# A change to a kernel

A Trainium2 kernel in Tile. Each change is traced through the code before it is run; then its result is given, and at the end why.

## The inputs

From the reference program:

~~~python
D_MODEL = 1024
BATCH = 1
SEQ = 2048
DEPTH = 1
MIX_WIDTH = D_MODEL
ATTN_WIDTH = MIX_WIDTH // 2
HEAD_DIM = 64
N_HEADS = ATTN_WIDTH // HEAD_DIM
SSM_WIDTH = MIX_WIDTH - ATTN_WIDTH
SSM_GROUP = 16
N_SSM_GROUPS = SSM_WIDTH // SSM_GROUP
STATE_DIM = 64
Q_BLOCK = 128
D_FF = ((8 * D_MODEL // 3 + 127) // 128) * 128
CONV_WIDTH = 3
IN_COLS = 3 * ATTN_WIDTH + N_HEADS + SSM_WIDTH
N_MOD = 6
EPS = 1e-6
NEG_INF = -1e30
kernel_name = "fox_s5_hymba_convffn_adaln"
_drawn_inputs = setup_inputs
def setup_inputs(seed: int = 0) -> dict:
    key = jax.random.key(seed)
    ks = jax.random.split(key, 26)
    f32 = jnp.float32
    nrm = lambda k, shp, s: jax.random.normal(k, shp, f32) * s
    L, D, G, P, C = DEPTH, D_MODEL, N_SSM_GROUPS, STATE_DIM, SSM_GROUP
    a_im_base = math.pi * jnp.arange(P, dtype=f32)
    return {
        "x": nrm(ks[0], (BATCH, SEQ, D), 1.0),
        "c": nrm(ks[1], (BATCH, D), 1.0),
        "w_ada": nrm(ks[2], (L, D, N_MOD * D), 0.5 * D ** -0.5),
        "b_ada": nrm(ks[3], (L, N_MOD * D), 0.02),
        "g_mix": 1.0 + nrm(ks[4], (L, D), 0.02),
        "w_in": nrm(ks[5], (L, D, IN_COLS), D ** -0.5),
        "b_fgate": 3.0 + nrm(ks[6], (L, N_HEADS), 0.5),
        "a_re": -0.5 + nrm(ks[7], (L, G, P), 0.01),
        "a_im": a_im_base + nrm(ks[8], (L, G, P), 0.01),
        "log_dt": jax.random.uniform(ks[9], (L, G), f32, math.log(1e-3), math.log(1e-1)),
        "ssm_b_re": nrm(ks[10], (L, G, P, C), (2 * C) ** -0.5),
        "ssm_b_im": nrm(ks[11], (L, G, P, C), (2 * C) ** -0.5),
        "ssm_c_re": nrm(ks[12], (L, G, C, P), (2 * P) ** -0.5),
        "ssm_c_im": nrm(ks[13], (L, G, C, P), (2 * P) ** -0.5),
        "d_skip": nrm(ks[14], (L, G, C), 1.0),
        "w_glu": nrm(ks[15], (L, G, C, C), C ** -0.5),
        "b_glu": nrm(ks[16], (L, G, C), 0.02),
        "g_attn_out": 1.0 + nrm(ks[17], (L, ATTN_WIDTH), 0.02),
        "g_ssm_out": 1.0 + nrm(ks[18], (L, SSM_WIDTH), 0.02),
        "w_out": nrm(ks[19], (L, MIX_WIDTH, D), MIX_WIDTH ** -0.5),
        "g_ffn": 1.0 + nrm(ks[20], (L, D), 0.02),
        "w_up": nrm(ks[21], (L, D, 2 * D_FF), D ** -0.5),
        "conv_w": nrm(ks[22], (L, CONV_WIDTH, D_FF), CONV_WIDTH ** -0.5),
        "conv_b": nrm(ks[23], (L, D_FF), 0.02),
        "w_down": nrm(ks[24], (L, D_FF, D), D_FF ** -0.5),
        "g_final": 1.0 + nrm(ks[25], (D,), 0.02),
    }
def setup_inputs(seed=0):
    import zlib
    import numpy as np
    out = dict(_drawn_inputs(seed))
    spreads = {}
    factors = {'g_mix': 8.0,
     'a_re': 64.0,
     'a_im': 27.464,
     'log_dt': 34.68,
     'ssm_b_re': 37.496,
     'ssm_b_im': 41.488,
     'ssm_c_re': 35.288,
     'ssm_c_im': 40.336,
     'b_glu': 8.0,
     'g_attn_out': 25.982,
     'g_ssm_out': 24.509,
     'g_ffn': 8.0,
     'conv_b': 23.362,
     'g_final': 7.878}
    for name, (base, spread) in spreads.items():
        noise = np.random.default_rng([zlib.crc32(name.encode()), seed]).standard_normal(out[name].shape)
        drawn = base * np.exp(spread * noise) if base else spread * noise
        out[name] = __import__('jax').numpy.asarray(drawn.astype(out[name].dtype))
    for name, factor in factors.items():
        out[name] = (out[name] * factor).astype(out[name].dtype)
    return out
~~~

## The kernel

This version passes the check below. Parts that the changes do not touch are left out, as marked.

~~~python
import itertools
import math
from contextlib import ExitStack, contextmanager
import numpy as np
import concourse.bass as bass
import concourse.tile as tile
from concourse import mybir
from concourse.masks import make_identity
from concourse._compat import with_exitstack
F32 = mybir.dt.float32
F32R = mybir.dt.float32r
BF16 = mybir.dt.bfloat16
# ... lines 13 to 16 left out
PSUM = bass.MemoryType.PSUM
DRAM = bass.MemoryType.DRAM
P = 128
S = 2048
D = 1024
KT = D // P
NB = 4
TB = S // NB
H = 8
NG = 32
NPAIR = NG // 2
DFF = 2816
# ... lines 29 to 35 left out
XB = 6
OPD = 0
RT = 1
# ... lines 39 to 56 left out
    for cc, (c0, n) in enumerate(((1024, 256), (1280, 256), (1536, 264), (1800, 256))):
# ... lines 58 to 60 left out
class Weights:
# ... lines 62 to 93 left out
    def get_kept(self, off, n):
# ... lines 95 to 104 left out
        self.nc.scalar.copy(hi[:, :n], raw[:, :n])
        return hi, lo
@with_exitstack
def hybrid_layer(ctx, tc, x, c_t, w_ada, b_col, gains, w_flat, bf_row, a_re, a_im, log_dt,
                 sb_re, sb_im, sc_re, sc_im, dskip, glu, bglu, conv, out):
    nc = tc.nc
    V, A, G, T, Q = nc.vector, nc.scalar, nc.gpsimd, nc.tensor, nc.sync
    const = ctx.enter_context(tc.tile_pool(name="const", bufs=1))
    wpool = ctx.enter_context(tc.tile_pool(name="w", bufs=2))
    small = ctx.enter_context(tc.tile_pool(name="small", bufs=4))
# ... lines 115 to 130 left out
    ones = const.tile([P, 1], F32, name="ones")
    G.memset(ones, 1.0)
# ... lines 133 to 146 left out
    bcol = const.tile([P, 48], F32, name="bcol")
    Q.dma_start(bcol, b_col)
    ct = const.tile([P, 8], F32, name="ct")
    Q.dma_start(ct, c_t)
    mod = {k: const.tile([P, 8], F32, name=f"mod_{k}") for k in ("gm", "sm", "tm", "gf", "sf", "tf")}
    ss_att = const.tile([P, 4 * NB], F32, name="ss_att")
    r_x = ct
# ... lines 154 to 164 left out
        V.tensor_scalar(out=i, in0=v.bitcast(I32), scalar1=1, scalar2=None, op0=ALU.logical_shift_right)
        V.tensor_scalar(out=i, in0=i, scalar1=-1.0, scalar2=RSQRT_MAGIC, op0=ALU.mult, op1=ALU.add)
# ... lines 167 to 175 left out
    sil = const.tile([P, 8], F32, name="sil")
    A.activation(sil, ct, AF.Tanh, scale=0.5)
    V.tensor_scalar(out=sil, in0=sil, scalar1=1.0, scalar2=0.5, op0=ALU.add, op1=ALU.mult)
    V.tensor_tensor(out=sil, in0=sil, in1=ct, op=ALU.mult)
    def dt(name, shape):
        return dram.tile(shape, F32, name=name)
    qb_d = [dt(f"qb{b}", [H, 2, 64, TB]) for b in range(NB)]
    kb_d = [dt(f"kb{b}", [H, 2, 64, TB]) for b in range(NB)]
    cum_d = dt("cum", [2, H, S])
    v_d = [dt(f"v{b}", [4, P, H, 2, 64]) for b in range(NB)]
    u_d = dt("u_d", [S, 512])
    att_d = [dt(f"att{b}", [4, P, TB]) for b in range(NB)]
    ssm_d = [dt(f"ssm{b}", [TB, 512]) for b in range(NB)]
# ... lines 189 to 194 stand in the diff
    vfu_slots, qk_slots, out_slots, up_slots, dn_slots = [], [], [], [], []
    for _, n, _, kn in _in_slots():
        vfu_slots.append((off, n * kn, n)); off += P * n * kn
    for _ in range(8):
        qk_slots.append((off, 1024)); off += P * 1024
    for _ in range(8):
        out_slots.append((off, 1024)); off += P * 1024
# ... lines 202 to 208 left out
    def opened(stack, name, **kw):
        return stack.enter_context(tc.tile_pool(name=name, reuse_waits="tile", **kw))
# ... lines 211 to 214 left out
    vq_psum = opened(vqp_ctx, "vq_ps", bufs=1, space=PSUM, side="right")
    in_ctx = ExitStack()
    qs_psum = in_ctx.enter_context(tc.tile_pool(name="qs_ps", bufs=1, space=PSUM))
    in_ps = in_ctx.enter_context(tc.tile_pool(name="in_ps", bufs=1, space=PSUM))
    xp = in_ctx.enter_context(tc.tile_pool(name="x", bufs=3))
    st = in_ctx.enter_context(tc.tile_pool(name="stage", bufs=2))
    def proj_ps():
        return in_ps.tile([P, 512], F32, name="proj_ps", tag="proj", bufs=4)
    def misc_ps():
        return in_ps.tile([P, 512], F32, name="misc_ps", tag="misc", bufs=1)
    def prep_ps():
        return in_ps.tile([P, 512], F32, name="prep_ps", tag="prep", bufs=1)
    def vq_ps():
        return vq_psum.tile([P, 512], F32, name="vq_ps", tag="vq", bufs=1)
    def pair_ps(pool):
        n = itertools.count()
        return lambda: vq_ps() if next(n) % 2 else pool.tile([P, 512], F32, name="qs_ps", tag="qs", bufs=1)
# ... lines 232 to 248 left out
    def ada_first(between):
        ps_fns = (vq_ps, lambda: qs_psum.tile([P, TB], F32, name="ada_ps", tag="qs", bufs=1))
        for hf in range(2):
            cols, js = slice(hf * TB, (hf + 1) * TB), slice(hf * 4, hf * 4 + 4)
            ps = ps_fns[hf]()
            for k in range(KT):
                nm = "h_lo" if hf == 0 else "h_hi"
                wt = hp.tile([P, TB], F32, name="wada", tag=nm, bufs=9)
# ... lines 257 to 270 stand in the diff
            wt = xp.tile([P, D], F32, name="wada", tag="xt", bufs=XB)
            Q.dma_start(wt, w_ada[sec, k])
            if k == 0:
                E.tensor_scalar(out=acc, in0=wt, scalar1=sil[:, 0:1], scalar2=None, op0=ALU.mult)
            else:
                E.scalar_tensor_tensor(out=acc, in0=wt, scalar=sil[:, k : k + 1], in1=acc, op0=ALU.mult, op1=ALU.add)
        return acc
    def ada_col(acc, ps_fn, sec, dst, j0=0, n=8):
        ps = ps_fn()
        for j in range(n):
            T.matmul(ps[:, j : j + 1], lhsT=acc[:, j * P : (j + 1) * P], rhs=ones[:, 0:1], start=True, stop=True)
        c0 = sec * 8 + j0
        V.tensor_tensor(out=dst, in0=ps[:, 0:n], in1=bcol[:, c0 : c0 + n], op=ALU.add)
    def fold_gain(dst, g0):
        V.scalar_tensor_tensor(out=dst, in0=dst, scalar=1.0, in1=gain[:, g0 : g0 + 8], op0=ALU.add, op1=ALU.mult)
    sq_pool = [xp]
    def sum_squares(acc, first, src, cols, eng, tmp=None):
        if first:
            A.activation(acc[:, cols], src, AF.Square)
        else:
            sq = sq_pool[-1].tile([P, TB], F32, name="sq", tag="sq", bufs=2)[:, cols] if tmp is None else tmp
            A.activation(sq, src, AF.Square)
            eng.tensor_tensor(out=acc[:, cols], in0=acc[:, cols], in1=sq, op=ALU.add)
    def sq_acc():
        return sq_pool[-1].tile([P, TB], F32, name="sq_acc", tag="sq_acc", bufs=2)
    def token_sums(ps, acc, s0, n):
        for i in range(n):
            T.matmul(ps[:, i : i + 1], lhsT=acc[:, (s0 + i) * P : (s0 + i + 1) * P], rhs=ones[:, 0:1],
                     start=True, stop=True)
    def over_channels(ps, r, n):
        for i in range(n):
            T.transpose(ps[:, i * P : (i + 1) * P], r[:, i : i + 1].broadcast_to([P, P]), ident)
    def norm_sums(acc, ps_fn, late=False):
        ps = ps_fn()
        token_sums(ps, acc, 0, 4)
        return rsqrt_mean(ps[:, 0:4], 4, D, late)
    def norm_factor(acc, ps_fn, direct=False, late=False):
        return spread(norm_sums(acc, ps_fn, late), ps_fn, direct)
    def spread(r, ps_fn, direct=False):
        ps = ps_fn()
        over_channels(ps, r, 4)
        if direct:
            return ps
        rt = sq_pool[-1].tile([P, TB], F32, name="rt", tag="rt", bufs=RT)
        A.copy(rt, ps)
        return rt
    def h_parts():
        return [hp.tile([P, TB], F32R, name=f"h_{nm}", tag=f"h_{nm}", bufs=9) for nm in ("hi", "lo")]
    def split_h(f, shift=None, parts=None):
        hi, lo = parts or h_parts()
        if shift is None:
            A.copy(hi, f)
            V.tensor_tensor(out=lo, in0=f, in1=hi.bitcast(F32), op=ALU.subtract)
        else:
            A.activation(hi, f, AF.Identity, bias=shift)
            V.scalar_tensor_tensor(out=lo, in0=f, scalar=shift, in1=hi.bitcast(F32), op0=ALU.add, op1=ALU.subtract)
# ... lines 327 to 329 left out
    def modulate(rows, rt, scale, shift, keep=None):
        res = []
        for k in range(KT):
            f = h_f()
            V.scalar_tensor_tensor(out=f, in0=rows[k // 2][:, k % 2], scalar=scale[:, k : k + 1], in1=rt,
                                   op0=ALU.mult, op1=ALU.mult)
            if keep is not None:
                Q.dma_start(keep[k], f)
            res.append(split_h(f, shift[:, k : k + 1]))
        return res
    def load_x(b):
        rows, acc = [], sq_acc()
        for j in range(4):
            xt = xp.tile([P, 2, TB], F32, name="xt", tag="xt", bufs=XB)
            Q.dma_start(xt, x[b, j])
# ... lines 345 to 354 stand in the diff
        for k in range(KT):
            hi, lo = h_parts()
            f, sc = rows[k // 2][:, k % 2], mod["gm"][:, k : k + 1]
            A.activation(hi, f, AF.Copy, scale=sc)
            V.scalar_tensor_tensor(out=lo, in0=f, scalar=sc, in1=hi.bitcast(F32), op0=ALU.mult, op1=ALU.subtract)
            res.append((hi, lo))
        return res
    sm_hl = [st.tile([P, 8], F32R, name=f"sm_{nm}", bufs=1) for nm in ("hi", "lo")]
    bf2 = st.tile([P, H], F32, name="bf2", bufs=1)
    cmask = st.tile([P, 16], F32, name="cmask", bufs=1)
    V.reduce_max(out=cmask, in_=ident.rearrange("k (r c) -> k c r", r=8), axis=AX.X)
    def u_shifts(wu):
        A.copy(sm_hl[0], mod["sm"])
        V.tensor_tensor(out=sm_hl[1], in0=mod["sm"], in1=sm_hl[0].bitcast(F32), op=ALU.subtract)
        for cc in (2, 3):
# ... lines 370 to 372 left out
            for k in range(KT):
                wh, wl = (t[:, (k % 4) * n : (k % 4 + 1) * n] for t in sl[k // 4])
                lh, ll = (t[:, k : k + 1].broadcast_to([P, P]) for t in sm_hl)
                for j, (lt, rt) in enumerate(((lh, wh), (lh, wl), (ll, wh))):
                    T.matmul(ps[:, 0:n], lhsT=lt, rhs=rt, start=(k == 0 and j == 0), stop=(k == KT - 1 and j == 2))
            c0 = 8 if cc == 2 else 0
            if cc == 2:
                V.tensor_tensor(out=bf2, in0=ps[:, 0:8], in1=bf, op=ALU.add)
            t = st.tile([P, 256], F32, name="ust", tag="ust").rearrange("p (g c) -> p g c", c=16)
            V.tensor_tensor(out=t, in0=ps[:, c0 : c0 + 256].rearrange("p (g c) -> p g c", c=16),
                            in1=cmask.unsqueeze(1).broadcast_to([P, 16, 16]), op=ALU.mult)
# ... lines 384 to 392 left out
    def token_rows(pss, h, s0, sl, n):
        for k in range(KT):
            hi, lo = h[k]
            wh, wl = sl[k // 4]
            c0 = (k % 4) * n
            for i, ps in enumerate(pss):
                ts = slice((s0 + i) * P, (s0 + i + 1) * P)
                lh, ll = hi[:, ts], lo[:, ts]
                for j, (lt, rt) in enumerate(((lh, wh), (lh, wl), (ll, wh))):
# ... lines 402 to 408 stand in the diff
            pss = [proj_ps() for _ in range(4)] if (b, cc) in ((2, 2),) else [None] * 4
            if pss[0] is not None:
                token_rows(pss, h, 0, sl, n)
            for s, ps in enumerate(pss):
                if ps is None:
                    ps = proj_ps()
# ... lines 415 to 424 stand in the diff
                copy(ust, ps[:, c0 : c0 + 256])
                t0 = b * TB + s * P
                Q.dma_start(u_d[t0 : t0 + P, (cc - 2) * 256 : (cc - 1) * 256], ust)
        return h
    def proj_qkv(b, h, vq_ps, hook=None, each=iter(())):
        def qk(ms):
            ws = [weights.get(*qk_slots[m]) for m in ms]
            pss = [vq_ps() for _ in ms]
            for k in range(KT):
                hi, lo = h[k]
                for (wh, wl), ps in zip(ws, pss):
                    a, bb = wh[:, k * P : (k + 1) * P], wl[:, k * P : (k + 1) * P]
                    for i, (lt, rt) in enumerate(((a, hi), (a, lo), (bb, hi))):
                        mark[0] = T.matmul(ps, lhsT=lt, rhs=rt, start=(k == 0 and i == 0), stop=(k == KT - 1 and i == 2))
            for m, ps in zip(ms, pss):
# ... lines 440 to 442 left out
                A.activation(hi, ps, AF.Copy, scale=sc)
# ... lines 444 to 456 left out
        for cc in range(2):
            sl = [weights.get(*vfu_slots[cc * 2 + kh][:2]) for kh in range(2)]
            for s in range(4):
                ps = vq_ps()
# ... lines 461 to 463 left out
                A.copy(vst[:, :, 0, :], pv)
# ... lines 465 to 475 left out
        V.tensor_scalar(out=xx, in0=src, scalar1=88.0, scalar2=-170.0, op0=ALU.min, op1=ALU.max)
        V.tensor_scalar(out=n, in0=xx, scalar1=LOG2E, scalar2=MAGIC, op0=ALU.mult, op1=ALU.add)
        V.tensor_scalar(out=n, in0=n, scalar1=MAGIC, scalar2=None, op0=ALU.subtract)
        V.scalar_tensor_tensor(out=r, in0=n, scalar=-LN2_HI, in1=xx, op0=ALU.mult, op1=ALU.add)
        V.scalar_tensor_tensor(out=r, in0=n, scalar=-LN2_LO, in1=r, op0=ALU.mult, op1=ALU.add)
        cs = [1.0 / 5040, 1.0 / 720, 1.0 / 120, 1.0 / 24, 1.0 / 6, 0.5, 1.0]
        V.tensor_scalar(out=p, in0=r, scalar1=cs[0], scalar2=cs[1], op0=ALU.mult, op1=ALU.add)
# ... lines 483 to 485 left out
        V.tensor_tensor(out=p, in0=p, in1=r, op=ALU.mult)
        V.tensor_scalar(out=p, in0=p, scalar1=1.0, scalar2=None, op0=ALU.add)
        V.tensor_scalar(out=e, in0=n, scalar1=0.5, scalar2=MAGIC, op0=ALU.mult, op1=ALU.add)
        V.tensor_scalar(out=e, in0=e, scalar1=MAGIC, scalar2=None, op0=ALU.subtract)
        V.tensor_tensor(out=n, in0=n, in1=e, op=ALU.subtract)
# ... lines 491 to 496 left out
    bf = const.tile([P, H], F32, name="bf")
    Q.dma_start(bf, bf_row)
    f_all = st.tile([P, 16, H], F32, name="f_all", bufs=1)
    def forget():
        shp = [P, P]
        slots = [t[:, i * P : (i + 1) * P] for t in (xp.tile([P, D], F32, name="fg", tag="xt", bufs=XB) for _ in range(2))
                 for i in range(8)]
        def tl(nm, d=F32):
            return slots.pop().bitcast(d) if d != F32 else slots.pop()
        off_m = tl("off_m")
        G.memset(off_m, 1.0)
        ov = off_m.rearrange("p (h t) -> p h t", h=H)
        G.affine_select(out=ov, in_=ov, pattern=[[-16, H], [0, 16]], compare_op=ALU.is_ge, fill=0.0, base=0,
                        channel_multiplier=1)
# ... lines 511 to 519 stand in the diff
        V.reciprocal(out=q, in_=q)
        V.tensor_tensor(out=q, in0=q, in1=e, op=ALU.mult)
        V.tensor_tensor(out=s2, in0=q, in1=q, op=ALU.mult)
        V.tensor_scalar(out=y, in0=s2, scalar1=1.0 / 17, scalar2=1.0 / 15, op0=ALU.mult, op1=ALU.add)
        for m in (13, 11, 9, 7, 5, 3, 1):
            V.tensor_tensor(out=y, in0=y, in1=s2, op=ALU.mult)
            V.tensor_scalar(out=y, in0=y, scalar1=1.0 / m, scalar2=None, op0=ALU.add)
        V.scalar_tensor_tensor(out=y, in0=y, scalar=-2.0, in1=q, op0=ALU.mult, op1=ALU.mult)
        V.scalar_tensor_tensor(out=y, in0=z, scalar=0.0, in1=y, op0=ALU.min, op1=ALU.add)
        ps = misc_ps()
# ... lines 530 to 532 left out
        V.tensor_tensor_scan(out=cum, data0=ones.broadcast_to([P, P]), data1=lf, initial=0.0, op0=ALU.mult, op1=ALU.add)
        ps2 = misc_ps()
# ... lines 535 to 537 left out
        V.tensor_scalar(out=cum, in0=cum, scalar1=offs, scalar2=-1.0, op0=ALU.add, op1=ALU.mult)
        chi, clo = tl("hi", F32R), tl("lo", F32R)
        V.tensor_copy(chi, cum)
        V.tensor_tensor(out=clo, in0=cum, in1=chi.bitcast(F32), op=ALU.subtract)
# ... lines 542 to 547 left out
        V.tensor_scalar(out=n, in0=w, scalar1=2.0 / math.pi, scalar2=MAGIC, op0=ALU.mult, op1=ALU.add)
        V.tensor_scalar(out=n, in0=n, scalar1=MAGIC, scalar2=None, op0=ALU.subtract)
# ... lines 550 to 557 left out
        V.tensor_scalar(out=r, in0=r, scalar1=0.8, scalar2=-0.8, op0=ALU.min, op1=ALU.max)
        V.tensor_tensor(out=r2, in0=r, in1=r, op=ALU.mult)
        V.tensor_scalar(out=sp, in0=r2, scalar1=1.0 / 362880, scalar2=-1.0 / 5040, op0=ALU.mult, op1=ALU.add)
# ... lines 561 to 563 left out
        V.tensor_tensor(out=sp, in0=sp, in1=r, op=ALU.mult)
        V.tensor_scalar(out=cp, in0=r2, scalar1=-1.0 / 3628800, scalar2=1.0 / 40320, op0=ALU.mult, op1=ALU.add)
# ... lines 566 to 568 left out
        V.tensor_scalar(out=q, in0=n, scalar1=0.25, scalar2=MAGIC, op0=ALU.mult, op1=ALU.add)
        V.tensor_scalar(out=q, in0=q, scalar1=MAGIC, scalar2=-4.0, op0=ALU.subtract, op1=ALU.mult)
        V.tensor_tensor(out=q, in0=q, in1=n, op=ALU.add)
        V.tensor_scalar(out=q, in0=q, scalar1=2.0, scalar2=-2.0, op0=ALU.min, op1=ALU.max)
        V.scalar_tensor_tensor(out=t, in0=q, scalar=-1.0, in1=q, op0=ALU.mult, op1=ALU.max)
        V.tensor_scalar(out=n, in0=t, scalar1=-1.0, scalar2=2.0, op0=ALU.mult, op1=ALU.add)
        V.tensor_tensor(out=q, in0=q, in1=n, op=ALU.mult)
        V.tensor_scalar(out=t, in0=t, scalar1=-1.0, scalar2=1.0, op0=ALU.mult, op1=ALU.add)
        V.tensor_tensor(out=sn, in0=q, in1=cp, op=ALU.mult)
        V.tensor_tensor(out=n, in0=t, in1=sp, op=ALU.mult)
        V.tensor_tensor(out=sn, in0=sn, in1=n, op=ALU.add)
        V.tensor_tensor(out=cn, in0=t, in1=cp, op=ALU.mult)
        V.tensor_tensor(out=n, in0=q, in1=sp, op=ALU.mult)
        V.tensor_tensor(out=cn, in0=cn, in1=n, op=ALU.subtract)
# ... lines 583 to 590 left out
    def ssm_tables(pp):
        misc_ps = prep_ps
# ... lines 593 to 609 left out
        V.tensor_tensor(out=zr, in0=ar, in1=dtt, op=ALU.mult)
        V.tensor_tensor(out=zi, in0=ai, in1=dtt, op=ALU.mult)
# ... lines 612 to 618 left out
        V.tensor_tensor(out=lr[:, 1, :], in0=e1, in1=wc, op=ALU.mult)
        V.tensor_tensor(out=li[:, 1, :], in0=e1, in1=ws, op=ALU.mult)
        for m in (1, 2, 4):
            fr = lr[:, m : m + 1, :].broadcast_to([P, m, NPAIR])
            fi = li[:, m : m + 1, :].broadcast_to([P, m, NPAIR])
            cmul(V, lr[:, m + 1 : 2 * m + 1, :], li[:, m + 1 : 2 * m + 1, :], lr[:, 1 : m + 1, :], li[:, 1 : m + 1, :],
                 fr, fi, t8[:, 0:m, :])
        V.tensor_tensor(out=r8, in0=e1, in1=e1, op=ALU.mult)
        V.tensor_tensor(out=r8, in0=r8, in1=r8, op=ALU.mult)
        V.tensor_tensor(out=r8, in0=r8, in1=r8, op=ALU.mult)
        nr, den, fr, fi = tl("nr"), tl("den"), tl("fr"), tl("fi")
        V.tensor_scalar(out=nr, in0=lr[:, 1, :], scalar1=1.0, scalar2=None, op0=ALU.subtract)
        ni = li[:, 1, :]
        V.tensor_tensor(out=den, in0=ar, in1=ar, op=ALU.mult)
        V.tensor_tensor(out=t4, in0=ai, in1=ai, op=ALU.mult)
        V.tensor_tensor(out=den, in0=den, in1=t4, op=ALU.add)
        V.reciprocal(out=den, in_=den)
        V.tensor_tensor(out=fr, in0=nr, in1=ar, op=ALU.mult)
        V.tensor_tensor(out=t4, in0=ni, in1=ai, op=ALU.mult)
        V.tensor_tensor(out=fr, in0=fr, in1=t4, op=ALU.add)
        V.tensor_tensor(out=fr, in0=fr, in1=den, op=ALU.mult)
        V.tensor_tensor(out=fi, in0=ni, in1=ar, op=ALU.mult)
        V.tensor_tensor(out=t4, in0=nr, in1=ai, op=ALU.mult)
        V.tensor_tensor(out=fi, in0=fi, in1=t4, op=ALU.subtract)
        V.tensor_tensor(out=fi, in0=fi, in1=den, op=ALU.mult)
# ... lines 644 to 663 left out
        for j in range(8):
            A.copy(lrr[:, j, :], lr[:, 7 - j, :])
            A.copy(lir[:, j, :], li[:, 7 - j, :])
# ... lines 667 to 669 left out
        for i0, tr_, ti_ in ((3, pl_re, pl_im), (7, ph_re, ph_im)):
            G.memset(tr_[:, :, 0:1], 1.0)
            G.memset(ti_[:, :, 0:1], 0.0)
            for i in range(4):
                m = 1 << i
                shp = [P, NPAIR, m]
                cmul(V, tr_[:, :, m : 2 * m], ti_[:, :, m : 2 * m], tr_[:, :, 0:m], ti_[:, :, 0:m],
                     wr[i + i0].unsqueeze(2).broadcast_to(shp), wi[i + i0].unsqueeze(2).broadcast_to(shp), pt8[:, :, 0:m])
        def batches(marks):
# ... lines 679 to 681 left out
            for q in range(4):
                with tc.issue_after(marks[q].ins):
                    qs = slice(4 * q, 4 * q + 4)
                    td = tab_d[q].rearrange("q p n -> p q n")
                    def powers(t, n):
                        return t.rearrange("p m q -> p q m")[:, qs, :].unsqueeze(3).broadcast_to([P, 4, n, 16])
                    def coef(t, n):
                        return t[:, qs, :].unsqueeze(2).broadcast_to([P, 4, n, 16])
                    rt = tl("rt", [P, 2, 16, 16])
# ... lines 691 to 694 left out
                    cmul(V, e_re, e_im, coef(bbr, 8), coef(bbi, 8), powers(lrr, 8), powers(lir, 8),
                         rt.rearrange("p q a b -> p (q a b)").rearrange("p (q m c) -> p q m c", q=4, m=8))
                    for r0 in range(0, 4, 2):
# ... lines 698 to 700 left out
                        hr_, hi_, lr_, li_ = (t[:, ps_, :].unsqueeze(d).broadcast_to(shp)
                                              for t, d in ((ph_re, 3), (ph_im, 3), (pl_re, 2), (pl_im, 2)))
                        cmul(V, c_t_, s_t_, hr_, hi_, lr_, li_, rt)
                        G.dma_start(td[:, r0 : r0 + 2, 256:512], c_t_.rearrange("p q a b -> p q (a b)"))
                        G.dma_start(td[:, r0 : r0 + 2, 512:768], s_t_.rearrange("p q a b -> p q (a b)"))
                    for half in range(2):
                        ps = misc_ps()
# ... lines 708 to 715 left out
                        V.tensor_tensor(out=dg, in0=ident[0:16, 0:16].unsqueeze(1).broadcast_to([16, 4, 16]),
                                        in1=dsq.unsqueeze(2).broadcast_to([16, 4, 16]), op=ALU.mult)
# ... lines 718 to 721 left out
                    for pr in range(4):
                        wb = tl("wb", [P, 2 * P])
                        ps = misc_ps()
                        for a, e in enumerate((e_re, e_im)):
                            T.transpose(ps[:, a * P : (a + 1) * P], e[:, pr].rearrange("p j c -> p (j c)"), ident)
                        A.copy(wb, ps[:, 0 : 2 * P])
                        Q.dma_start(td[:, pr, 0:256], wb)
                    for a, f in enumerate((f_re, f_im)):
                        c0 = 768 + a * P
                        Q.dma_start(td[:, :, c0 : c0 + P], f[:, :, 1:9, :].rearrange("p q m c -> p q (m c)"))
        return batches
    def ssm(sp, sps):
        hb = sp.tile([P, NG], F32, name="hb", bufs=1)
        Q.dma_start(hb, bglu)
        V.tensor_scalar(out=hb, in0=hb, scalar1=0.5, scalar2=None, op0=ALU.mult)
# ... lines 737 to 739 left out
        def stage_a(p, vin):
# ... lines 741 to 752 left out
            csb = cs.unsqueeze(1).broadcast_to([P, 2, 256])
            snb = sn.unsqueeze(1).broadcast_to([P, 2, 256])
            ps = sps.tile([P, 512], F32, name="in_ps", tag="in", bufs=1)
            c0 = (p % 4) * 32
            for kb in range(2):
                uc = sp.tile([P, 2, 8, 16], F32, name="uc", tag="uc")
                A.copy(uc, vin[kb][:, :, c0 : c0 + 32].rearrange("k j (g c) -> k g j c", g=2))
                for g in range(2):
# ... lines 761 to 769 stand in the diff
                for g in range(2):
                    T.matmul(ss[g * 64 : (g + 1) * 64, a * 256 : (a + 1) * 256], lhsT=wb[:, a, g * 64 : (g + 1) * 64],
                             rhs=ug[:, g, :], start=True, stop=True)
            sv = ss.rearrange("p (a k) -> p a k", a=2)
            m1 = sp.tile([P, 2, 256], F32, name="m1", tag="m1")
            m2 = sp.tile([P, 2, 256], F32, name="m2", tag="m2")
            V.tensor_tensor(out=m1, in0=sv, in1=csb, op=ALU.mult)
# ... lines 777 to 780 left out
            for a in range(2):
                V.tensor_tensor_scan(out=gg[:, a], data0=r8[:, p : p + 1].broadcast_to([P, 256]), data1=m1[:, a],
# ... lines 783 to 789 left out
            return ft, ttg, glt, ug, hs
        def stage_b(p, vout, ft, ttg, glt, ug, hs):
            yp = sps.tile([P, 512], F32, name="y_ps", tag="y", bufs=1)
            for g in range(2):
                yo = yp[:, g * 256 : (g + 1) * 256]
                T.matmul(yo, lhsT=ttg[:, g, :], rhs=ug[:, g, :], start=True, stop=False)
# ... lines 796 to 798 left out
            A.activation(y2, yp, AF.Square, scale=math.sqrt(0.044715))
            V.scalar_tensor_tensor(out=y2, in0=y2, scalar=1.0, in1=yp, op0=ALU.add, op1=ALU.mult)
            A.activation(y2, y2, AF.Tanh, scale=math.sqrt(2.0 / math.pi))
# ... lines 802 to 808 left out
            for g in range(2):
                A.activation(th[:, g * 256 : (g + 1) * 256], gp[:, g * 256 : (g + 1) * 256], AF.Tanh, scale=0.25,
# ... lines 811 to 813 left out
            c0 = (p % 4) * 32
# ... lines 815 to 819 left out
            for kb in range(2):
                A.activation(vout[kb][:, :, c0 : c0 + 32].rearrange("k t (g c) -> k g t c", g=2),
                             pt[:, kb * 256 : (kb + 1) * 256].rearrange("k (g t c) -> k g t c", g=2, t=8), AF.Copy, scale=0.25)
        vin = vout = None
        pend = None
        for p in range(NPAIR + 1):
# ... lines 826 to 835 left out
            if pend is not None:
# ... lines 837 to 840 left out
                if pp_ % 4 == 3:
                    cols = slice((pp_ // 4) * P, (pp_ // 4 + 1) * P)
                    for kb in range(2):
                        for hf in range(2):
                            dst = ssm_d[kb * 2 + hf][:, cols].rearrange("(k j) c -> k j c", j=8)
                            Q.dma_start(dst, vout[kb][hf * 64 : (hf + 1) * 64])
            pend = nxt
    def att_max(b, h):
# ... lines 849 to 861 left out
        def part(ch, s):
# ... lines 863 to 867 left out
            to = mx[:, s, ch : ch + 1]
            if ch == b:
                sc = ps[:, 0 : (s + 1) * P]
                V.tensor_tensor_reduce(out=sc, in0=sc, in1=mask_q[:, (3 - s) * P :], scale=1.0, scalar=3.0 * NEG,
                                       op0=ALU.add, op1=ALU.max, accum_out=to)
            else:
                V.reduce_max(out=to, in_=ps[:, 0:n], axis=AX.X)
# ... lines 875 to 898 left out
    def att_main(b, h, qa, qb, ka):
        o_ps = att_ps.tile([P, 512], F32, name="o_ps", tag="o", bufs=1)
        acc = [att_pool.tile([P, TB], F32, name=f"acc{j}", tag=f"acc{j}", bufs=1) for j in range(2 if b else 1)]
        state = {"first": True, "held": None, "kb": None, "vt": None, "acc": [False, False]}
        def part(ch, i):
# ... lines 904 to 911 left out
            c0 = min(i * P, 256) if ch == b else 0
# ... lines 913 to 925 left out
            if e0 > c0:
                G.memset(pf[:, c0:e0], 0.0)
            A.activation(pf[:, e0:], ps[:, e0:], AF.Exp)
            A.copy(ph[:, cs], pf[:, cs])
# ... lines 930 to 933 left out
            if not state["acc"][j]:
                eng.tensor_copy(acc[j], pf)
                state["acc"][j] = True
            else:
                eng.tensor_tensor(out=acc[j][:, cs], in0=acc[j][:, cs], in1=pf[:, cs], op=ALU.add)
# ... lines 939 to 945 left out
        def fin():
# ... lines 947 to 955 left out
            A.copy(at[mine], o_ps[other])
            V.tensor_tensor(out=at[mine], in0=o_ps[mine], in1=at[mine], op=ALU.add)
            if b > 0:
                V.tensor_tensor(out=acc[0], in0=acc[0], in1=acc[1], op=ALU.add)
            A.copy(sums[mine], acc[0][other])
            V.tensor_tensor(out=sums[mine], in0=sums[mine], in1=acc[0][mine], op=ALU.add)
# ... lines 962 to 969 left out
            A.copy(rx.rearrange("p (a n) -> p a n", n=64), rd.unsqueeze(2).broadcast_to([P, 8, 64]))
# ... lines 971 to 979 left out
            if h == H - 1:
# ... lines 981 to 989 left out
    def attention(blocks, lead=0):
        heads = [(b, h) for b in blocks for h in range(H)]
# ... lines 992 to 1005 left out
    def ada_late(sec, key):
        late_acc.append((ada_acc(sec, V), sec, key))
    def ada_cols():
        with tc.issue_after(mark[0].ins):
            while late_acc:
                acc, sec, key = late_acc.pop(0)
                ada_col(acc, prep_ps, sec, mod[key])
    def ada_mid(pool, sec, key):
        for hf in range(2):
            acc = pool.tile([P, TB], F32, name="ada_mid", tag="ka2", bufs=1)
            for k in range(KT):
                wt = att_pool.tile([P, TB], F32, name="wada", tag=f"ka{3 + k % 2}", bufs=1)
                Q.dma_start(wt, w_ada[sec, k, :, hf * TB : (hf + 1) * TB])
                sc = sil[:, k : k + 1]
                if k == 0:
                    V.tensor_scalar(out=acc, in0=wt, scalar1=sc, scalar2=None, op0=ALU.mult)
                else:
                    V.scalar_tensor_tensor(out=acc, in0=wt, scalar=sc, in1=acc, op0=ALU.mult, op1=ALU.add)
                if k == KT - 1:
                    ada_col(acc, max_ps, sec, mod[key][:, hf * 4 : hf * 4 + 4], hf * 4, 4)
                yield
    ap_ = in_ctx.enter_context(tc.tile_pool(name="ada", bufs=1))
    with tc.tile_pool(name="prep", bufs=1) as pp, tc.tile_pool(name="wu", bufs=1) as wup:
        wu = []
        def between(hf):
            if hf == 0:
                wu.extend(load_u_weights(wup, vfu_slots[4:5]))
                wu.append(load_x(2))
            else:
                wu.extend(load_u_weights(wup, vfu_slots[5:6]))
        ada_first(between)
        rows0 = wu.pop(1)
        batches = ssm_tables(pp)
# ... lines 1039 to 1050 stand in the diff
        proj_qkv(1, h, pair_ps(qs_psum))
        ada_late(4, "gf")
        h = proj_u(0, rows0, wu)
        ada_late(3, "sf")
        forget()
        ada_cols()
        fold_gain(mod["gf"], 8)
        ada_late(2, "tm")
    proj_qkv(0, h, pair_ps(qs_psum), ada_cols)
# ... lines 1060 to 1071 left out
    qs_ps = pair_ps(qs_last_ps)
    def qs_last():
        return qs_last_ps.tile([P, 512], F32, name="qs_ps", tag="qs", bufs=1)
# ... lines 1075 to 1079 left out
    def row(tag="row"):
        return row_pool[tag].tile([P, 2, TB], F32, name="row", tag="row", bufs=4)
# ... lines 1082 to 1085 left out
    def mix_t(b, tag="row", late_parts=None, ps_fn=None):
# ... lines 1087 to 1095 left out
        rows, ss = [], small.tile([P, 8], F32, name="ss")
        for s in range(4):
            t = row(tag)
# ... lines 1099 to 1102 left out
            rows.append(t)
        res = {}
        rs = rsqrt_mean(ss[:, 0:4], 4, 512)
        for s in range(4):
            f = rows[s][:, 1]
            V.tensor_scalar(out=f, in0=f, scalar1=rs[:, s : s + 1], scalar2=None, op0=ALU.mult)
        for k in range(4):
            ps = ps_fn()
            for s in range(4):
                T.transpose(ps[:, s * P : (s + 1) * P], rows[s][:, 1, k * P : (k + 1) * P], ident)
            f = scratch()
            A.activation(f, ps, AF.Copy, scale=gain[:, 20 + k : 21 + k])
            res[4 + k] = split_h(f, parts=parts(4 + k))
        ra = spread(rsqrt_mean(ss_att[:, 4 * b : 4 * b + 4], 4, 512), ps_fn)
        for k in range(4):
            f = rows[k][:, 0]
# ... lines 1119 to 1121 left out
    def out_proj(b, mt, tag="row", hooks={}):
        xs, acc = [], sq_acc()
        for j in range(4):
            t = row(tag)
            Q.dma_start(t, x[b, j])
            xs.append(t)
        for d in range(8):
# ... lines 1129 to 1131 left out
            for k in (4, 5, 6, 7, 0, 1, 2, 3):
                hi, lo = mt[k]
                a, bb = wh[:, k * P : (k + 1) * P], wl[:, k * P : (k + 1) * P]
                for lt, rt in ((a, hi), (a, lo), (bb, hi)):
                    mark[0] = T.matmul(ps, lhsT=lt, rhs=rt, start=(i == 0), stop=(i == 23))
                    i += 1
            f = xs[d // 2][:, d % 2]
            V.scalar_tensor_tensor(out=f, in0=ps, scalar=mod["tm"][:, d : d + 1], in1=f, op0=ALU.mult, op1=ALU.add)
            if b in x1_d:
                Q.dma_start(x1_d[b][d], f)
            sum_squares(acc, d == 0, f, slice(0, TB), V)
# ... lines 1143 to 1145 left out
        return xs, acc
    def h2_of(b, xs, acc):
        ps_fn = ff_ps if b == 0 else op_ps
        return modulate(xs, norm_factor(acc, ps_fn, True, b == 0), mod["gf"], mod["sf"])
    def up(h2, i):
        pss = []
        for br in range(2):
# ... lines 1153 to 1155 left out
            for k in range(KT):
                hi, lo = h2[k]
                a, bb = wh[:, k * P : (k + 1) * P], wl[:, k * P : (k + 1) * P]
                for lt, rt in ((a, hi), (a, lo), (bb, hi)):
                    filler(ps, lt, rt, n, 23)
# ... lines 1161 to 1168 left out
        V.scalar_tensor_tensor(out=t, in0=gs[:, 1 : TB + 1], scalar=cv[:, i, 1:2], in1=t, op0=ALU.mult, op1=ALU.add)
        V.scalar_tensor_tensor(out=t, in0=gs[:, 2 : TB + 2], scalar=cv[:, i, 2:3], in1=t, op0=ALU.mult, op1=ALU.add)
        A.activation(gs[:, 0:TB], t, AF.Tanh, scale=0.5)
        V.scalar_tensor_tensor(out=t, in0=gs[:, 0:TB], scalar=1.0, in1=t, op0=ALU.add, op1=ALU.mult)
        V.scalar_tensor_tensor(out=t, in0=t, scalar=0.5, in1=pss[1], op0=ALU.mult, op1=ALU.mult)
# ... lines 1174 to 1198 left out
    def finish(b, sq):
        rt = norm_factor(sq, op_ps, late=b == 1)
# ... lines 1201 to 1213 left out
    def up_rows(f1, one):
# ... lines 1215 to 1219 left out
        f2, t1 = [], []
# ... lines 1221 to 1236 left out
    def up_pair(i, ops, ups):
# ... lines 1238 to 1325 left out
        t1 = comb(b12, b11, c13[:, 0])
# ... lines 1327 to 1332 left out
    def down_both(ap, rp, dps, misc):
# ... lines 1334 to 1337 left out
        def w_cols(f0, n, d):
            raw = wpool.tile([P, WSLOT], F32, name="w_raw", tag="w_raw", bufs=2)
            o, c0 = 0, 0
# ... lines 1341 to 1493 left out
        for b in (2, 3):
# ... lines 1495 to 1510 left out
            else:
# ... lines 1512 to 1528 left out
                rows = ap.tile([P, 6 * P], F32, name="rows", tag="s12", bufs=2)
                with tc.high_priority():
                    for p in range(2):
                        finish_last(3, y[3], r[p], p, rows, misc, bank)
    def norm_of(b, yt, sq, misc):
        ps = misc()
        token_sums(ps, sq, 0, 4)
        r = rsqrt_mean(ps[:, 0:4], 4, D, True)
        rt = spread(r, misc, True)
        rb = []
        def norm(ds):
            if not rb:
                rb.append(sq_pool[-1].tile([P, TB], F32, name="rt", tag="rt", bufs=RT))
                A.copy(rb[0], rt)
            for d in ds:
                if d in (1, 3, 5):
                    A.activation(yt[d], yt[d], AF.Copy, scale=gain[:, 24 + d : 25 + d])
                    G.tensor_tensor(out=yt[d], in0=yt[d], in1=rb[0], op=ALU.mult)
                else:
                    V.scalar_tensor_tensor(out=yt[d], in0=yt[d], scalar=gain[:, 24 + d : 25 + d], in1=rt,
# ... lines 1549 to 1552 left out
    def last_factor(yt, sq, p, ps_fn):
# ... lines 1554 to 1557 left out
        for t in (sq, end):
            for i in range(2):
                c = (2 * p + i) * P
                T.matmul(ps[:, i : i + 1], lhsT=t[:, c : c + P], rhs=ones[:, 0:1], start=(t is sq and i == 0),
                         stop=(t is end), skip_group_check=True)
        return rsqrt_mean(ps[:, 0:2], 2, D, True)
    def finish_last(b, yt, r, p, rows, ps_fn, bank):
        ts = slice(p * 256, (p + 1) * 256)
        rt = ra = ps_fn()[:, 0:256]
        over_channels(rt, r, 2)
# ... lines 1568 to 1570 left out
        rb = rows[:, ts]
        rb_copy = A.copy(rb, ra)
        for d in (1, 0, 3, 2, 5, 4, 7, 6):
            o = yt[d][:, ts]
            if d in (0, 2, 4):
                A.activation(o, o, AF.Copy, scale=gain[:, 24 + d : 25 + d])
                G.tensor_tensor(out=o, in0=o, in1=rb, op=ALU.mult)
            else:
                with ExitStack() as late:
                    if d > 5:
                        late.enter_context(tc.issue_after(root_of[0][0].ins))
                    V.scalar_tensor_tensor(out=o, in0=o, scalar=gain[:, 24 + d : 25 + d], in1=rt,
# ... lines 1583 to 1585 left out
    with tc.tile_pool(name="ssm", bufs=2) as sp, tc.tile_pool(name="ssm_ps", bufs=1, space=PSUM) as sps:
# ... lines 1587 to 1592 left out
    fps = opened(ff_ctx, "ffn_ps", bufs=2, space=PSUM)
    row_pool = {"row": opened(rp_ctx, "rows", bufs=4)}
    fp = opened(fp_ctx, "ffn", bufs=2)
    actp = opened(act_ctx, "act", bufs=6)
    sq_pool.append(fp)
    with tc.high_priority():
        mt = mix_t(0)
# ... lines 1600 to 1610 stand in the diff
    sc_extra += [qs_last, vq_ps]
    with tc.high_priority():
        x1, sq1 = out_proj(0, mt)
        yt += [y_tile(d, F32) for d in range(8)]
        h2 = h2_of(0, x1, sq1)
    attention((1, 2, 3), LEAD)
    att_ctx.close()
# ... lines 1618 to 1625 left out
    def block2(step):
        if step == 0:
            ops["r2"] = norm_sums(ops["sq2"], op_ps, True)
        else:
            one = h_rows(ops["x2"], spread(ops["r2"], op_ps, True))
            ops["f1"] = [one(k) for k in range(8)]
    def block3():
        steps = up_rows(ops["f1"], h_rows(xb, spread(ops["r3"], op_ps, True)))
        rows = next(steps)
        for nm in ("b11", "b21"):
            ops[nm] = [split_h(f) for f in rows[nm]]
        next(steps)
        ops["t1"] = [split_h(f, parts=late_pair(late, 14)) for f in rows["t1"]]
        next(steps)
        spare = [f("hh", [P, TB + 2 * (f is vq_a)], F32R)[:, 0:TB] for f in (vq_b, vq_c, vq_a) for _ in range(2)]
        ops["t2"] = [split_h(f, parts=late_pair(late, 14) if k < 3 else spare[0:2]) for k, f in enumerate(rows["t2"])]
        next(steps)
        ops["b22"] = [split_h(rows["b22"][k], parts=spare[2 + 2 * k : 4 + 2 * k] if k < 2 else None) for k in range(3)]
        return steps, rows
    for b in range(2):
        i = 0
        for g, n in enumerate(FFG):
# ... lines 1648 to 1657 left out
            for d in range(8):
# ... lines 1659 to 1667 left out
                if last and d == OPD:
                    with behind():
                        r = norm_sums(sq1 if b == 0 else sqb, op_ps, b == 1)
                if last and d == OPD + 1:
                    with behind():
                        if b == 0:
                            h2 = modulate(x1n, spread(r, op_ps, True), mod["gf"], mod["sf"])
                        else:
                            ops["r3"] = r
                            steps, rows = block3()
# ... lines 1678 to 1686 left out
    with tc.high_priority():
        ops["b22"].append(split_h(rows["b22"][3], parts=late_pair(up, 6)))
# ... lines 1689 to 1691 left out
        ops["t3"] = [split_h(f, parts=new()) for f, new in zip(rows["t3"], free)]
        next(steps)
        ops["t4"] = [split_h(f, parts=[part(fp, 1, f"yt{2 * k + j}") for j in range(2)]) for k, f in enumerate(rows["t4"])]
# ... lines 1695 to 1708 left out
    with ExitStack() as stk:
# ... lines 1710 to 1713 left out
        def misc():
            return dps.tile([P, 512], F32, name="misc_ps", tag="misc", bufs=2)
        down_both(ap, rp, dps, misc)
    hp_ctx.close()
def _layout(inp):
# ... lines 1719 to 1737 left out
    for i in range(NFF):
        for br in range(2):
            c0 = br * DFF + i * P
# ... lines 1741 to 1785 left out
~~~

## The check

Each version is built for the chip and then run in the instruction-level simulator with its race detector on. The run must end, and the outputs must be finite and agree with the reference within bounds. A version can fail by a data race, a semaphore race, a deadlock, NaN or inf, wrong values, a read of memory that it has not written, or a refusal by the build. The simulator fills memory that was never written with NaN and refuses most reads of bytes that still belong to an earlier tile. Tile gives a tile its slot at its first write; tiles of one tag take their slots in the order in which the code first writes them, while other ready work may be reordered; a deadlock over slots is found when the kernel is built.

## Change 1, to the kernel above

~~~diff
--- before.py
+++ after.py
@@ -189,6 +189,7 @@
     tab_d = [dt(f"tab{q}", [4, P, 1024]) for q in range(4)]
     tt_d = [dt(f"tt{q}", [8, P, P]) for q in range(4)]
     x1_d = {b: [dt(f"x1_{b}_{d}", [P, TB]) for d in range(8)] for b in (2, 3)}
+    f_d = dt("f3", [KT, P, TB])
     act_d = {i: dt(f"act{i}", [2, P, 2, TB]) for i in FIRST + LAST}
     op_d = {j: {k: dt(f"op{j}{k}", [P, 2, TB]) for k in KINDS} for js in JOINT for j in js}
     off = 0
@@ -257,14 +258,27 @@
                 Q.dma_start(wt, w_ada[1, k, :, cols])
                 T.matmul(ps[0:1, :], lhsT=sil[:, k : k + 1], rhs=wt, start=(k == 0), stop=(k == KT - 1))
             between(hf)
-            row = ap_.tile([P, D], F32, name="ada_acc", tag="ada_acc", bufs=2)[:, 0:TB]
-            A.copy(row[0:1, :], ps[0:1, :])
-            pc = prep_ps()
-            for j in range(4):
-                T.matmul(pc[:, j : j + 1], lhsT=row[0:1, j * P : (j + 1) * P], rhs=ones[0:1, 0:1], start=True, stop=True)
             gm = mod["gm"][:, js]
-            V.tensor_tensor(out=gm, in0=pc[:, 0:4], in1=bcol[:, 8 + hf * 4 : 12 + hf * 4], op=ALU.add)
+            ada_row(ps, 1, hf, gm)
             V.scalar_tensor_tensor(out=gm, in0=gm, scalar=1.0, in1=gain[:, js], op0=ALU.add, op1=ALU.mult)
+    def ada_row(ps, sec, hf, to):
+        row = ap_.tile([P, D], F32, name="ada_acc", tag="ada_acc", bufs=2)[:, 0:TB]
+        A.copy(row[0:1, :], ps[0:1, :])
+        pc = prep_ps()
+        for j in range(4):
+            T.matmul(pc[:, j : j + 1], lhsT=row[0:1, j * P : (j + 1) * P], rhs=ones[0:1, 0:1], start=True, stop=True)
+        c0 = sec * 8 + hf * 4
+        V.tensor_tensor(out=to, in0=pc[:, 0:4], in1=bcol[:, c0 : c0 + 4], op=ALU.add)
+    def ada_shift():
+        pss = [vq_ps(), qs_psum.tile([P, TB], F32, name="ada_ps", tag="qs", bufs=1)]
+        for k in range(KT):
+            wt = xp.tile([P, D], F32, name="wada", tag="xt", bufs=XB)
+            Q.dma_start(wt, w_ada[0, k])
+            for hf in range(2):
+                T.matmul(pss[hf][0:1, :], lhsT=sil[:, k : k + 1], rhs=wt[:, hf * TB : (hf + 1) * TB], start=(k == 0),
+                         stop=(k == KT - 1))
+        for hf in range(2):
+            ada_row(pss[hf], 0, hf, mod["sm"][:, hf * 4 : hf * 4 + 4])
     def ada_acc(sec, E):
         acc = ap_.tile([P, D], F32, name="ada_acc", tag="ada_acc", bufs=2)
         for k in range(KT):
@@ -345,10 +359,9 @@
             rows.append(xt)
             for a in range(2):
                 sum_squares(acc, j == 0 and a == 0, xt[:, a], slice(0, TB), V)
-        if b < 2:
+        if b != 2:
             return rows, norm_factor(acc, misc_ps)
-        r = norm_sums(acc, misc_ps)
-        V.tensor_copy(r_x[:, (b - 2) * 4 : (b - 1) * 4], r)
+        V.tensor_copy(r_x[:, 0:4], norm_sums(acc, misc_ps))
         return rows, None
     def scaled(rows):
         res = []
@@ -402,7 +415,7 @@
                     mark[0] = T.matmul(ps[:, 0:n], lhsT=lt, rhs=rt[:, c0 : c0 + n], start=(k == 0 and j == 0),
                              stop=(k == KT - 1 and j == 2))
     def proj_u(b, rows, wu):
-        h = modulate(*rows, mod["gm"], mod["sm"]) if b < 2 else scaled(rows[0])
+        h = modulate(*rows, mod["gm"], mod["sm"], f_d if b == 3 else None) if b != 2 else scaled(rows[0])
         for cc in (2, 3):
             n = vfu_slots[cc * 2][2]
             sl = wu[(cc - 2) * 2 : (cc - 2) * 2 + 2]
@@ -415,10 +428,10 @@
                     token_rows([ps], h, s, sl, n)
                 c0 = 8 if cc == 2 else 0
                 def copy(o, i):
-                    if b < 2:
+                    if b != 2:
                         A.copy(o, i)
                     else:
-                        A.activation(o, i, AF.Copy, scale=r_x[:, (b - 2) * 4 + s : (b - 2) * 4 + s + 1])
+                        A.activation(o, i, AF.Copy, scale=r_x[:, s : s + 1])
                 if cc == 2:
                     copy(f_all[:, b * 4 + s, :], ps[:, 0:8])
                 ust = st.tile([P, 256], F32, name="ust", tag="ust")
@@ -511,9 +524,9 @@
         G.affine_select(out=off_m, in_=off_m, pattern=[[1, P]], compare_op=ALU.is_ge, fill=0.0, base=-1,
                         channel_multiplier=-1)
         z, az, q, s2, y = tl("z"), tl("az"), tl("q"), tl("s2"), tl("y")
-        for t0, shift in ((0, bf), (8, bf2)):
-            V.tensor_tensor(out=z.rearrange("p (h t) -> p t h", h=H)[:, t0 : t0 + 8], in0=f_all[:, t0 : t0 + 8],
-                            in1=shift.unsqueeze(1).broadcast_to([P, 8, H]), op=ALU.add)
+        for t0, t1, shift in ((0, 8, bf), (8, 12, bf2), (12, 16, bf)):
+            V.tensor_tensor(out=z.rearrange("p (h t) -> p t h", h=H)[:, t0:t1], in0=f_all[:, t0:t1],
+                            in1=shift.unsqueeze(1).broadcast_to([P, t1 - t0, H]), op=ALU.add)
         V.scalar_tensor_tensor(out=az, in0=z, scalar=-1.0, in1=z, op0=ALU.mult, op1=ALU.min)
         e = exp_acc(None, az, shp, "fx", tl)
         V.tensor_scalar(out=q, in0=e, scalar1=2.0, scalar2=None, op0=ALU.add)
@@ -761,9 +774,9 @@
                     T.transpose(ps[:, g * 256 + kb * P : g * 256 + (kb + 1) * P],
                                 uc[:, g].rearrange("k j c -> k (j c)"), ident)
             ug = sp.tile([P, 2, 256], F32, name="ug", tag="ug")
-            A.copy(ug[:, :, 0:P], ps.rearrange("p (g k) -> p g k", g=2)[:, :, 0:P])
+            A.copy(ug.rearrange("p g k -> p (g k)"), ps)
             for g in range(2):
-                A.activation(ug[:, g, P:], ps[:, g * 256 + P : (g + 1) * 256], AF.Identity,
+                A.activation(ug[:, g, P : P + 64], ug[:, g, P : P + 64], AF.Identity,
                              bias=u_shift[:, 2 * p + g : 2 * p + g + 1])
             ss = sps.tile([P, 512], F32, name="ss_ps", tag="in", bufs=1)
             for a in range(2):
@@ -1039,12 +1052,10 @@
         wu += load_u_weights(wup, vfu_slots[6:8])
         marks = []
         for b in (2, 3, 1):
-            if b == 1:
-                ada_cols()
             h = proj_u(b, rows0 if b == 2 else load_x(b), wu)
             marks.append(mark[0])
             if b == 2:
-                ada_late(0, "sm")
+                ada_shift()
         u_shifts(wu)
         batches(marks + marks[-1:])
         rows0 = load_x(0)
@@ -1600,11 +1611,12 @@
     mid = itertools.chain(*(ada_mid(att_pool, sec, key) for sec, key in ((5, 'tf'),)))
     for b in (2, 3):
         h = []
-        rt = spread(r_x[:, (b - 2) * 4 : (b - 1) * 4], qs_ps, True)
+        rt = spread(r_x[:, 0:4], qs_ps, True) if b == 2 else None
         for k in range(KT):
             f = h_f()
-            Q.dma_start(f, x[b, k // 2][:, k % 2])
-            V.scalar_tensor_tensor(out=f, in0=f, scalar=mod["gm"][:, k : k + 1], in1=rt, op0=ALU.mult, op1=ALU.mult)
+            Q.dma_start(f, x[b, k // 2][:, k % 2] if b == 2 else f_d[k])
+            if b == 2:
+                V.scalar_tensor_tensor(out=f, in0=f, scalar=mod["gm"][:, k : k + 1], in1=rt, op0=ALU.mult, op1=ALU.mult)
             h.append(split_h(f, mod["sm"][:, k : k + 1]))
         proj_qkv(b, h, qs_ps, each=mid)
     ka_t.append(itertools.cycle(ka_all + aug_tiles(att_pool, "ka", 3, 2) + aug_tiles(fp, "kx", 1)))
~~~

### Trace

1. Hunks, in order.
 - Hunk 1: new DRAM tile `f_d`, `[KT, P, TB]`, name "f3".
 - Hunk 2: the tail of `ada_first` moves into `ada_row`. New `ada_shift` uses PSUM tags "vq", "qs" and "prep" and SBUF tags "xt" and "ada_acc".
 - Hunk 3: `load_x(3)` returns a spread factor (tags "misc" and "rt"). `r_x` keeps only columns 0:4.
 - Hunk 4: `proj_u(3)` calls `modulate` with `keep=f_d`.
 - Hunk 5: evacuation scales by `r_x` only for block 2.
 - Hunk 6: `forget` adds `bf2` to rows 8:12 and `bf` to rows 12:16.
 - Hunk 7: `stage_a` copies all 512 columns, then shifts 64 columns per group in place.
 - Hunk 8: `ada_late(0, "sm")` and the `ada_cols()` at b == 1 go; `ada_shift()` comes after block 2.
 - Hunk 9: the attention-phase projection of block 3 reads `f_d` and no longer calls `spread`.

2. `f_d`. Is every byte written before it is read, in the right form? `modulate` runs k = 0..7. It writes f = x * gm * rt, then `Q.dma_start(keep[k], f)` stores `[P, TB]` into `f_d[k]`, then `split_h(f, shift[:, k : k + 1])` follows. The shift is therefore absent from the stored data. The later loop loads `f_d[k]` for k = 0..7 and applies `split_h(f, mod["sm"][:, k : k + 1])`, adding the shift once. `rows[k // 2][:, k % 2]` and the old `x[b, k // 2][:, k % 2]` name the same channel block. The Trainium skill's page on DMA says that two DMAs on one queue are not ordered, so the shared Q queue proves nothing. The order comes from Tile's tracking of writes and reads on this pool tile, which places the completion wait. The store reads f while `split_h` only reads it, so there is no hazard inside `modulate`. Reuse of the slot by a later `h_f()` waits for every accessor, the store included. Closed.

3. `ada_row` in `ada_first`. With sec = 1, `c0 = sec * 8 + hf * 4` gives 8 and 12, the old slices. `gm` is defined before the call, and `ada_row` is bound before `ada_first(between)` runs. The arithmetic is unchanged. Only `row[0:1, :]` is written, and the matmuls read only `row[0:1, ...]`, so no unwritten partition is read.

4. `ada_shift`, accumulation. k = 0: `wt` is `[P, 1024]` from `w_ada[0, 0]`; two matmuls with `start` write row 0 of "vq" and of "qs". k = 3: both accumulate. k = 7: both stop. Could interleaved open groups clear each other's bits? The PSUM page of the Trainium skill makes `first_mm` clear a whole 2 KiB bank over the written quadrants. Each tile is 512 fp32, one bank, and the two come from separate pools, so neither start touches the other group. Free width is 512, within the limit. Operands are fp32 in SBUF: `sil` from const and `wt` loaded by DMA.

5. `ada_shift`, values. `ada_row(pss[hf], 0, hf, ...)` turns row 0 into columns: `pc[:, j]` is the row segment times `ones[0:1, 0:1]`. For hf = 0, c0 = 0; for hf = 1, c0 = 4. The targets are `mod["sm"]` columns 0:4 and 4:8. The removed path computed the same sums with per-partition products, a ones matmul and the same bias columns. All eight columns are written before `proj_u(3)` reads them.

6. Slots around `ada_shift`. Does a tag form a cycle?
 - "vq" and "qs": earlier tiles are the two `ada_first` accumulators, released by their `A.copy`. Later users are `proj_qkv(1, ...)`.
 - "ada_acc", bufs 2: two `ada_first` rows, two `ada_shift` rows, then gf and sf, which are both held until `ada_cols()`, then tm. Two slots suffice; each row is released by its four matmuls.
 - "prep", bufs 1: each `pc` ends at its `V.tensor_tensor`. The batches' tiles come later in code order and wait on marks from matmuls that do not need those tiles.
 - "xt", XB = 6: block 2's four rows end in `scaled`; then eight `wt` tiles, each released by two matmuls; then four for block 3. All are 4 KiB per partition. The removed `ada_late` also took eight.
 No wait points backward.

7. `load_x(3)`. `norm_factor(acc, misc_ps)` takes "misc" twice, the first released after `rsqrt_mean`, the second after `A.copy(rt, ps)`. "rt" has RT = 1: block 3's factor is held until its eighth `modulate` product, and block 1's is written after that. Could block 1's copy hold up block 3's splits on ScalarE? The copy cannot take its slot until the release, and Tile emits it with that condition; block 3's products depend on nothing from block 1. Block 2's `(rows, None)` is used only as `rows[0]`. The call `modulate(*rows, mod["gm"], mod["sm"], f_d ...)` fills the five parameters in order.

8. `r_x`. It is `ct`, whose printed reads that build `sil` precede the write. Columns 0:4 are written for block 2. Evacuation indexes s = 0..3 there, and `spread(r_x[:, 0:4], ...)` is reached only for b == 2. Printed code reads columns 4:8 nowhere after the change.

9. Removed `ada_cols()`. The late list is now empty at b == 1, and gf, sf and tm still meet later drains. `u_shifts` reads `mod["sm"]` after the loop, already written by `ada_shift`. `mark[0]` is set only in projections, so `marks.append(mark[0])` before `ada_shift` still names block 2's last matmul.

10. Forget gate. Row index is b * 4 + s, so block 2 owns 8..11 and block 3 owns 12..15. `bf2` is the shift product plus `bf`, right for unshifted block 2 only; block 3's columns now include the shift, so `bf` is right. Slice widths 8, 4, 4 match the broadcasts and together cover 16 rows of z.

11. `stage_a`. Does the 64-column window name block 2? The output side stores `vout[kb][hf * 64 : (hf + 1) * 64]` into `ssm_d[kb * 2 + hf]`, so kb = 1, rows 0..63, is block 2. The transpose puts row k at column g * 256 + kb * P + k, hence `P : P + 64`. Flattening ug gives g * 256 + k, equal to the PSUM layout, so the full copy is in place. The activation then reads and writes identical fp32 addresses element by element, and Tile orders it after the copy as a tracked read-after-write. Block 3's 64 columns stay unshifted because `proj_u(3)` already added the shift.

12. Attention phase. `pair_ps` alternates "qs" and "vq", so dropping one call for b = 3 flips parity. Can two live tiles meet in one single-slot tag? Block 2 has one spread, eight qk tiles and eight value tiles: 17 calls, so block 3 starts on "vq" where the spread used to be. Consecutive calls still differ, so a pair of tiles in `qk` lands in separate tags whichever parity begins. The definition of `h_f` and the grouping of ms are left out, but neither is altered. With `rt = None`, no instruction for b = 3 uses it.

13. Weighing. No fault was found. SBUF and PSUM gain no new tag; DRAM gains 2 MiB. The riskiest new access is the read of `f_d[k]` long after its store, closed by `Q.dma_start(keep[k], f)` on a tracked DRAM tile, with the shift applied separately afterwards. Next is the early use of `mod["sm"]`, closed by `ada_shift()` standing before block 3's turn. The forecast is that the version passes; the remaining doubt lies in scheduling around left-out lines.

Verdict before the run: it passes the check (chance of passing: 90 in 100).

### Result

The version passed the check.

## Why change 1 passed

A near version read memory that it had not written, or went out of bounds:

~~~text
RuntimeError: Attempt to read data for sbuf tensor mod_sm_98 (id: 17) accessed memory that's uninitialized
~~~

From that version to this one:

~~~diff
--- before.py
+++ after.py
@@ -259,12 +259,25 @@
                 T.matmul(ps[0:1, :], lhsT=sil[:, k : k + 1], rhs=wt, start=(k == 0), stop=(k == KT - 1))
             between(hf)
-            row = ap_.tile([P, D], F32, name="ada_acc", tag="ada_acc", bufs=2)[:, 0:TB]
-            A.copy(row[0:1, :], ps[0:1, :])
-            pc = prep_ps()
-            for j in range(4):
-                T.matmul(pc[:, j : j + 1], lhsT=row[0:1, j * P : (j + 1) * P], rhs=ones[0:1, 0:1], start=True, stop=True)
             gm = mod["gm"][:, js]
-            V.tensor_tensor(out=gm, in0=pc[:, 0:4], in1=bcol[:, 8 + hf * 4 : 12 + hf * 4], op=ALU.add)
+            ada_row(ps, 1, hf, gm)
             V.scalar_tensor_tensor(out=gm, in0=gm, scalar=1.0, in1=gain[:, js], op0=ALU.add, op1=ALU.mult)
+    def ada_row(ps, sec, hf, to):
+        row = ap_.tile([P, D], F32, name="ada_acc", tag="ada_acc", bufs=2)[:, 0:TB]
+        A.copy(row[0:1, :], ps[0:1, :])
+        pc = prep_ps()
+        for j in range(4):
+            T.matmul(pc[:, j : j + 1], lhsT=row[0:1, j * P : (j + 1) * P], rhs=ones[0:1, 0:1], start=True, stop=True)
+        c0 = sec * 8 + hf * 4
+        V.tensor_tensor(out=to, in0=pc[:, 0:4], in1=bcol[:, c0 : c0 + 4], op=ALU.add)
+    def ada_shift():
+        pss = [vq_ps(), qs_psum.tile([P, TB], F32, name="ada_ps", tag="qs", bufs=1)]
+        for k in range(KT):
+            wt = xp.tile([P, D], F32, name="wada", tag="xt", bufs=XB)
+            Q.dma_start(wt, w_ada[0, k])
+            for hf in range(2):
+                T.matmul(pss[hf][0:1, :], lhsT=sil[:, k : k + 1], rhs=wt[:, hf * TB : (hf + 1) * TB], start=(k == 0),
+                         stop=(k == KT - 1))
+        for hf in range(2):
+            ada_row(pss[hf], 0, hf, mod["sm"][:, hf * 4 : hf * 4 + 4])
     def ada_acc(sec, E):
         acc = ap_.tile([P, D], F32, name="ada_acc", tag="ada_acc", bufs=2)
@@ -1040,10 +1053,8 @@
         marks = []
         for b in (2, 3, 1):
-            if b == 1:
-                ada_cols()
             h = proj_u(b, rows0 if b == 2 else load_x(b), wu)
             marks.append(mark[0])
             if b == 2:
-                ada_late(0, "sm")
+                ada_shift()
         u_shifts(wu)
         batches(marks + marks[-1:])
~~~

The change makes block 3 take the full `modulate` path, so `mod["sm"]` is now read at the second trip of `for b in (2, 3, 1):`. That is where it could most easily have broken. The rule comes from the check and the message: bytes must be written before their first read.

In this version `ada_shift()` runs at the end of trip b == 2. Its two `ada_row(pss[hf], 0, hf, mod["sm"][:, hf * 4 : hf * 4 + 4])` calls write columns 0:4 and 4:8. Only then does `proj_u(3, ...)` pass `shift[:, k : k + 1]` to `split_h`.

The near version kept `ada_late(0, "sm")`, which only computes an accumulator and appends it to `late_acc`. The write to `mod["sm"]` waits for `ada_cols()`, called at b == 1, one trip after block 3's read. Its run reported uninitialized memory in `mod_sm_98`. The message names the tensor and not the reading instruction, so block 3's `split_h` is the likely reader.

In the kernel before change 1 the same deferral was safe: blocks 2 and 3 both used `scaled`, which reads only `mod["gm"]`, and block 1, the first user of the shift, came after `ada_cols()`.

On a chip. No chip run of this version is shown, and a pass in the simulator leaves that open.

The trace in hindsight. The forecast was right. Step 5 decided it: all eight columns are written "before `proj_u(3)` reads them", which is the line the near version lacked. Step 13 ranked this access second, behind the `f_d` read.

Step 8 is loose as worded: "Printed code reads columns 4:8 nowhere after the change". `r_x` is `ct`, and both printed `sil` reads take all eight columns of `ct`. They precede the `r_x` write, so only reads through the name `r_x` stop at column 4.

Step 12's "block 3 starts on" one particular tag assumes no `qs_ps` call before block 2; the default of `ps_fn` in `mix_t` is left out. Steps 2 and 12 also lean on the omitted `h_f`. The pass shows that none of these failed in the simulator; it does not show which tag block 3 started on.

To carry over. When a change moves a block onto a path that reads a value computed late, find the instruction that finally writes that tile, not the call that only queues the work, and check that it stands before the new first read.
